# MoE narrow-expert path: 64-slot window, token-major gate and up projections, and a transpose of the product before the down projection

A Trainium2 kernel in raw Bass, reviewed for correctness before it was run.

## The reference

~~~python
import math
import jax, jax.numpy as jnp
from jax import lax
import numpy as np
D_MODEL = 2048
BATCH = 1
SEQ = 256
DEPTH = 1
DEC_BATCH = 8
DEC_SEQ = 4
PAST_LEN = 2048
PAGE_SIZE = 128
SSD_HEAD_DIM = 64
SSD_INNER = D_MODEL
SSD_HEADS = SSD_INNER // SSD_HEAD_DIM
SSD_GROUPS = 4
SSD_HEADS_PER_GROUP = SSD_HEADS // SSD_GROUPS
SSD_STATE = 128
SSD_CONV = 4
SSD_CONV_CH = SSD_INNER + 2 * SSD_GROUPS * SSD_STATE
SSD_CHUNK = 128
CONF_CH = D_MODEL
CONF_KERNEL = 31
N_GROUPS = 4
EXPERTS_PER_GROUP = 8
N_EXPERTS = N_GROUPS * EXPERTS_PER_GROUP
TOP_K_IN_GROUP = 2
D_FF_EXPERT = D_MODEL // 8
IN_SPLITS = (SSD_INNER, SSD_CONV_CH, SSD_HEADS, 2 * CONF_CH, D_MODEL, D_MODEL)
IN_COLS = sum(IN_SPLITS)
EPS = 1e-6
kernel_name = "hybrid_ssd_conformer_hmoe_adaln_step"
def _rmsnorm(x, g):
    x32 = x.astype(jnp.float32)
    y = x32 * lax.rsqrt(jnp.mean(x32 * x32, axis=-1, keepdims=True) + EPS)
    return (y * g.astype(jnp.float32)).astype(x.dtype)
def _layernorm(x, g, b):
    x32 = x.astype(jnp.float32)
    mu = jnp.mean(x32, axis=-1, keepdims=True)
    var = jnp.mean(jnp.square(x32 - mu), axis=-1, keepdims=True)
    y = (x32 - mu) * lax.rsqrt(var + EPS)
    return (y * g.astype(jnp.float32) + b.astype(jnp.float32)).astype(x.dtype)
def _split(a, sizes):
    idx = np.cumsum(sizes)[:-1].tolist()
    return jnp.split(a, idx, axis=-1)
def _causal_dwconv(u, prev, w, b):
    k = w.shape[0]
    padded = jnp.concatenate([prev.astype(u.dtype), u], axis=1)
    out = lax.conv_general_dilated(
        padded, w[:, None, :].astype(u.dtype), window_strides=(1,), padding='VALID',
        dimension_numbers=('NWC', 'WIO', 'NWC'), feature_group_count=u.shape[-1])
    return out + b.astype(u.dtype), padded[:, padded.shape[1] - (k - 1):]
def _ssd(x, dt, a, bm, cm, s0):
    f32 = jnp.float32
    dtype = x.dtype
    bsz, t, g, k, p = x.shape
    n = bm.shape[-1]
    L = SSD_CHUNK if t % SSD_CHUNK == 0 else t
    nc = t // L
    x = x.astype(f32).reshape(bsz, nc, L, g, k, p)
    dt = dt.astype(f32).reshape(bsz, nc, L, g, k)
    bm = bm.astype(f32).reshape(bsz, nc, L, g, n)
    cm = cm.astype(f32).reshape(bsz, nc, L, g, n)
    acum = jnp.cumsum(dt * a.astype(f32), axis=2)
    causal = jnp.tril(jnp.ones((L, L), dtype=bool))[None, None, :, :, None, None]
    seg = acum[:, :, :, None] - acum[:, :, None, :]
    decay = jnp.exp(jnp.where(causal, seg, -jnp.inf))
    cb = jnp.einsum('bcign,bcjgn->bcijg', cm, bm)
    m = cb[..., None] * decay * dt[:, :, None]
    y = jnp.einsum('bcijgk,bcjgkp->bcigkp', m, x)
    w_end = jnp.exp(acum[:, :, -1:] - acum) * dt
    local = jnp.einsum('bclgn,bclgk,bclgkp->bcgkpn', bm, w_end, x)
    chunk_decay = jnp.exp(acum[:, :, -1])
    def step(s, inp):
        dec, loc = inp
        return dec[..., None, None] * s + loc, s
    s_last, s_prev = lax.scan(step, s0.astype(f32),
                              (jnp.moveaxis(chunk_decay, 1, 0), jnp.moveaxis(local, 1, 0)))
    s_prev = jnp.moveaxis(s_prev, 0, 1)
    y = y + jnp.einsum('bclgn,bcgkpn->bclgkp', cm, s_prev) * jnp.exp(acum)[..., None]
    return y.reshape(bsz, t, g, k, p).astype(dtype), s_last.astype(dtype)
def _hier_moe(h, w_gr, b_gr, w_er, b_er, w_gate, w_up, w_down):
    f32 = jnp.float32
    bsz, t, d = h.shape
    hf = h.reshape(bsz * t, d)
    g_prob = jax.nn.softmax((hf @ w_gr + b_gr).astype(f32), axis=-1)
    g_top, g_idx = lax.top_k(g_prob, 1)
    e_logit = (hf @ w_er + b_er).astype(f32).reshape(-1, N_GROUPS, EXPERTS_PER_GROUP)
    e_logit = jnp.take_along_axis(e_logit, g_idx[:, :, None], axis=1)[:, 0]
    e_top, e_idx = lax.top_k(jax.nn.softmax(e_logit, axis=-1), TOP_K_IN_GROUP)
    e_top = e_top / jnp.sum(e_top, axis=-1, keepdims=True)
    within = jnp.sum(jax.nn.one_hot(e_idx, EXPERTS_PER_GROUP, dtype=f32) * e_top[..., None], axis=1)
    gate = (jax.nn.one_hot(g_idx[:, 0], N_GROUPS, dtype=f32) * g_top)[:, :, None] * within[:, None, :]
    gate = gate.reshape(-1, N_EXPERTS).astype(h.dtype)
    hidden = jax.nn.silu(jnp.einsum('td,edf->tef', hf, w_gate)) * jnp.einsum('td,edf->tef', hf, w_up)
    out = jnp.einsum('tef,efd->td', hidden * gate[:, :, None], w_down)
    return out.reshape(bsz, t, d)
def _layer(x, c, ssm0, sconv0, cconv0, norm_mix_g, norm_ffn_g, w_ada, b_ada, w_in,
           ssd_conv_w, ssd_conv_b, ssd_dt_bias, ssd_a_log, ssd_d, ssd_norm_g, w_ssd_out,
           conf_conv_w, conf_conv_b, conf_ln_g, conf_ln_b, w_conf_out, w_o,
           w_group_router, b_group_router, w_expert_router, b_expert_router,
           w_exp_gate, w_exp_up, w_exp_down):
    bsz, t, _ = x.shape
    G, K, P, N = SSD_GROUPS, SSD_HEADS_PER_GROUP, SSD_HEAD_DIM, SSD_STATE
    mod = jax.nn.silu(c) @ w_ada + b_ada
    sh1, sc1, g1, sh2, sc2, g2 = jnp.split(mod[:, None, :], 6, axis=-1)
    h = _rmsnorm(x, norm_mix_g) * (1 + sc1) + sh1
    z, xbc, dt_raw, glu_in, gate_ssd, gate_conf = _split(h @ w_in, IN_SPLITS)
    xbc, sconv_new = _causal_dwconv(xbc, sconv0, ssd_conv_w, ssd_conv_b)
    xbc = jax.nn.silu(xbc)
    xs, bm, cm = _split(xbc, (SSD_INNER, G * N, G * N))
    xs = xs.reshape(bsz, t, G, K, P)
    bm = bm.reshape(bsz, t, G, N)
    cm = cm.reshape(bsz, t, G, N)
    dt = jax.nn.softplus(dt_raw.astype(jnp.float32) + ssd_dt_bias.astype(jnp.float32)).reshape(bsz, t, G, K)
    a = -jnp.exp(ssd_a_log.astype(jnp.float32)).reshape(G, K)
    y, s_last = _ssd(xs, dt, a, bm, cm, ssm0.reshape(bsz, G, K, P, N))
    y = y + ssd_d.reshape(G, K, 1).astype(y.dtype) * xs
    y = y.reshape(bsz, t, G, K * P) * jax.nn.silu(z.reshape(bsz, t, G, K * P))
    y = _rmsnorm(y, ssd_norm_g.reshape(G, K * P))
    ssd_branch = y.reshape(bsz, t, SSD_INNER) @ w_ssd_out
    u_a, u_g = jnp.split(glu_in, 2, axis=-1)
    u = u_a * jax.nn.sigmoid(u_g)
    v, cconv_new = _causal_dwconv(u, cconv0, conf_conv_w, conf_conv_b)
    v = jax.nn.silu(_layernorm(v, conf_ln_g, conf_ln_b))
    conf_branch = v @ w_conf_out
    mixed = (jax.nn.sigmoid(gate_ssd) * ssd_branch + jax.nn.sigmoid(gate_conf) * conf_branch) @ w_o
    x = x + g1 * mixed
    h2 = _rmsnorm(x, norm_ffn_g) * (1 + sc2) + sh2
    x = x + g2 * _hier_moe(h2, w_group_router, b_group_router, w_expert_router, b_expert_router,
                           w_exp_gate, w_exp_up, w_exp_down)
    return x, s_last.reshape(bsz, SSD_HEADS, P, N), sconv_new, cconv_new
def _trunk(x, c, ssm, sconv, cconv, weights, final_norm_g):
    ssm_out, sconv_out, cconv_out = [], [], []
    for l in range(DEPTH):
        x, s1, s2, s3 = _layer(x, c, ssm[l], sconv[l], cconv[l], *[w[l] for w in weights])
        ssm_out.append(s1)
        sconv_out.append(s2)
        cconv_out.append(s3)
    return (_rmsnorm(x, final_norm_g), jnp.stack(ssm_out), jnp.stack(sconv_out), jnp.stack(cconv_out))
def setup_inputs(seed: int = 0) -> dict:
    key = jax.random.key(seed)
    ks = iter(jax.random.split(key, 40))
    def nrm(shape, scale):
        return jax.random.normal(next(ks), shape, jnp.float32) * scale
    dt0 = jnp.exp(jax.random.uniform(next(ks), (DEPTH, SSD_HEADS), jnp.float32,
                                     minval=math.log(1e-3), maxval=math.log(1e-1)))
    inp = {
        "x_prompt": nrm((BATCH, SEQ, D_MODEL), 1.0),
        "x_sample": nrm((DEC_BATCH, DEC_SEQ, D_MODEL), 1.0),
        "c_prompt": nrm((BATCH, D_MODEL), 1.0),
        "c_sample": nrm((DEC_BATCH, D_MODEL), 1.0),
        "state_ssm": nrm((DEPTH, DEC_BATCH, SSD_HEADS, SSD_HEAD_DIM, SSD_STATE), 0.1),
        "state_ssd_conv": nrm((DEPTH, DEC_BATCH, SSD_CONV - 1, SSD_CONV_CH), 1.0),
        "state_conf_conv": nrm((DEPTH, DEC_BATCH, CONF_KERNEL - 1, CONF_CH), 0.5),
        "norm_mix_g": 1.0 + nrm((DEPTH, D_MODEL), 0.02),
        "norm_ffn_g": 1.0 + nrm((DEPTH, D_MODEL), 0.02),
        "w_ada": nrm((DEPTH, D_MODEL, 6 * D_MODEL), 0.5 * D_MODEL ** -0.5),
        "b_ada": nrm((DEPTH, 6 * D_MODEL), 0.02),
        "w_in": nrm((DEPTH, D_MODEL, IN_COLS), D_MODEL ** -0.5),
        "ssd_conv_w": nrm((DEPTH, SSD_CONV, SSD_CONV_CH), SSD_CONV ** -0.5),
        "ssd_conv_b": nrm((DEPTH, SSD_CONV_CH), 0.02),
        "ssd_dt_bias": dt0 + jnp.log(-jnp.expm1(-dt0)),
        "ssd_a_log": jnp.log(jax.random.uniform(next(ks), (DEPTH, SSD_HEADS), jnp.float32, minval=1.0, maxval=16.0)),
        "ssd_d": 1.0 + nrm((DEPTH, SSD_HEADS), 0.1),
        "ssd_norm_g": 1.0 + nrm((DEPTH, SSD_INNER), 0.02),
        "w_ssd_out": nrm((DEPTH, SSD_INNER, D_MODEL), SSD_INNER ** -0.5),
        "conf_conv_w": nrm((DEPTH, CONF_KERNEL, CONF_CH), CONF_KERNEL ** -0.5),
        "conf_conv_b": nrm((DEPTH, CONF_CH), 0.02),
        "conf_ln_g": 1.0 + nrm((DEPTH, CONF_CH), 0.02),
        "conf_ln_b": nrm((DEPTH, CONF_CH), 0.02),
        "w_conf_out": nrm((DEPTH, CONF_CH, D_MODEL), CONF_CH ** -0.5),
        "w_o": nrm((DEPTH, D_MODEL, D_MODEL), D_MODEL ** -0.5),
        "w_group_router": nrm((DEPTH, D_MODEL, N_GROUPS), D_MODEL ** -0.5),
        "b_group_router": nrm((DEPTH, N_GROUPS), 0.01),
        "w_expert_router": nrm((DEPTH, D_MODEL, N_EXPERTS), D_MODEL ** -0.5),
        "b_expert_router": nrm((DEPTH, N_EXPERTS), 0.01),
        "w_exp_gate": nrm((DEPTH, N_EXPERTS, D_MODEL, D_FF_EXPERT), D_MODEL ** -0.5),
        "w_exp_up": nrm((DEPTH, N_EXPERTS, D_MODEL, D_FF_EXPERT), D_MODEL ** -0.5),
        "w_exp_down": nrm((DEPTH, N_EXPERTS, D_FF_EXPERT, D_MODEL), D_FF_EXPERT ** -0.5),
        "final_norm_g": 1.0 + nrm((D_MODEL,), 0.02),
    }
    return inp
def reference(x_prompt, x_sample, c_prompt, c_sample, state_ssm, state_ssd_conv, state_conf_conv,
              norm_mix_g, norm_ffn_g, w_ada, b_ada, w_in, ssd_conv_w, ssd_conv_b, ssd_dt_bias,
              ssd_a_log, ssd_d, ssd_norm_g, w_ssd_out, conf_conv_w, conf_conv_b, conf_ln_g,
              conf_ln_b, w_conf_out, w_o, w_group_router, b_group_router, w_expert_router,
              b_expert_router, w_exp_gate, w_exp_up, w_exp_down, final_norm_g):
    weights = (norm_mix_g, norm_ffn_g, w_ada, b_ada, w_in, ssd_conv_w, ssd_conv_b, ssd_dt_bias,
               ssd_a_log, ssd_d, ssd_norm_g, w_ssd_out, conf_conv_w, conf_conv_b, conf_ln_g,
               conf_ln_b, w_conf_out, w_o, w_group_router, b_group_router, w_expert_router,
               b_expert_router, w_exp_gate, w_exp_up, w_exp_down)
    bp = x_prompt.shape[0]
    dtp = x_prompt.dtype
    ssm_p0 = jnp.zeros((DEPTH, bp, SSD_HEADS, SSD_HEAD_DIM, SSD_STATE), dtp)
    sconv_p0 = jnp.zeros((DEPTH, bp, SSD_CONV - 1, SSD_CONV_CH), dtp)
    cconv_p0 = jnp.zeros((DEPTH, bp, CONF_KERNEL - 1, CONF_CH), dtp)
    y_prompt, ssm_p, sconv_p, cconv_p = _trunk(x_prompt, c_prompt, ssm_p0, sconv_p0, cconv_p0,
                                               weights, final_norm_g)
    y_sample, ssm_s, sconv_s, cconv_s = _trunk(x_sample, c_sample, state_ssm, state_ssd_conv,
                                               state_conf_conv, weights, final_norm_g)
    return (y_prompt, y_sample, ssm_p, sconv_p, cconv_p, ssm_s, sconv_s, cconv_s)
_drawn_inputs = setup_inputs
def setup_inputs(seed=0):
    import zlib
    import numpy as np
    out = dict(_drawn_inputs(seed))
    spreads = {}
    factors = {'norm_ffn_g': 6.142,
     'ssd_d': 4.783,
     'ssd_norm_g': 8.0,
     'conf_conv_b': 5.803,
     'conf_ln_g': 8.0,
     'conf_ln_b': 8.0,
     'b_group_router': 64.0,
     'b_expert_router': 8.0,
     'final_norm_g': 7.515}
    for name, (base, spread) in spreads.items():
        noise = np.random.default_rng([zlib.crc32(name.encode()), seed]).standard_normal(out[name].shape)
        drawn = base * np.exp(spread * noise) if base else spread * noise
        out[name] = __import__('jax').numpy.asarray(drawn.astype(out[name].dtype))
    for name, factor in factors.items():
        out[name] = (out[name] * factor).astype(out[name].dtype)
    return out
~~~

## The kernel before

This version passed the check below.

Parts that the change does not touch are left out, as marked.

~~~python
from contextlib import ExitStack, contextmanager, nullcontext
import concourse.bass as bass
from concourse import mybir
F32 = mybir.dt.float32
I32 = mybir.dt.int32
ALU = mybir.AluOpType
ACT = mybir.ActivationFunctionType
AX_X = mybir.AxisListType.X
ds = bass.ds
P = 128
D = 2048
KC = D // P
NP = 256
NB, NL = 8, 4
NS = NB * NL
T = NP + NS
NSEQ = 1 + NB
XC = 3072 // P
H = 32
G = 4
HD = 64
CK = 31
SK = 4
NE = 32
NG = 4
EG = 8
EPS = 1e-6
SLOTS = 2 * T
WIN = 128
UC = 256
RING = 4
TOK = [(0, P), (P, P), (NP, NS)]
Z0, X0, DT0, GLU0 = 0, D, D + 3072, D + 3072 + H
GS0, GC0 = GLU0 + 2 * D, GLU0 + 3 * D
GLU_N, XBC_N = 4, 3
MIXED = "pappappappap"
PHASES = [("ada", 4, "aaaa"), ("glu", 2, MIXED), ("gc", 1, MIXED), ("z1", 1, "papapapa"), ("co", 1, MIXED),
          ("xbc", 3, "pppp"), ("z2", 1, "pppp"), ("gs", 2, "pppp"), ("so", 1, MIXED), ("wo", 1, "papapapapapapapa")]
def phase_uses(name):
    steps, units = {n: (s, u) for n, s, u in PHASES}[name]
    return {**{b: steps * units.count("p") // 2 for b in range(4)},
            **{b: steps * units.count("a") // 2 for b in range(4, 8)}}
class Count:
    def __init__(self, sem):
        self.sem, self.n, self.off = sem, 0, 0
    def mark(self, ins):
        ins.then_inc(self.sem, 1)
        self.n += 1
    def wait(self, eng, back=0):
        eng.wait_ge(self.sem, self.off + self.n - back)
    def link(self, eng, ins):
        self.mark(ins)
        self.wait(eng)
    @contextmanager
    def loop(self, i, trips, per):
        start = self.n
        self.off = i * per
        yield
        assert self.n == start + per, self.n - start
        self.n, self.off = start + trips * per, 0
USES = [
    ("x", {0: 4, 1: 4, 2: 4, 3: 4}), ("c", {4: 1}), ("vec", {5: 1, 6: 1}), ("cst", {4: 4, 5: 4, 6: 4, 7: 4}),
    ("n1", {4: 1}), ("ada", phase_uses("ada")), ("glu", phase_uses("glu")), ("tail", {4: 1, 5: 1, 6: 1, 7: 1}),
    ("gc", phase_uses("gc")), ("ln", {4: 1}), ("z1", phase_uses("z1")), ("lnsq", {5: 1}), ("dt", {6: 1}),
    ("co", phase_uses("co")), ("cum", {7: 1}), ("sst", {4: 1, 5: 1}), ("xbc", phase_uses("xbc")),
    ("z2", phase_uses("z2")), ("xtail", {4: 2, 5: 2, 6: 1, 7: 1}), ("ssd", {0: 32, 1: 32, 2: 20, 3: 20, 4: 16, 5: 16, 6: 16, 7: 16}),
    ("gn", {4: 1, 5: 1, 6: 1, 7: 1}), ("so", phase_uses("so")),
    ("wo", phase_uses("wo")), ("n2", {4: 1}), ("route", {5: 1, 6: 1, 7: 1}),
    ("gates", {0: 1, 1: 1, 2: 1, 3: 1}), ("gather", {b: 8 for b in range(6)}),
# ... lines 70 to 79 left out
def hybrid_step(nc, a, o):
    with ExitStack() as ctx:
        def sb(name, shape, dt=F32):
            return ctx.enter_context(nc.sbuf_tensor(name, shape, dt))
        def sem(name):
            return ctx.enter_context(nc.semaphore(name))
        ring = sb("ring", [P, RING, KC, UC])
        xT = sb("xT", [P, KC, T])
        hT = sb("hT", [P, KC, T])
        ident = sb("ident", [P, P])
        ones = sb("ones", [P, P])
        upper = sb("upper", [P, P])
# ... lines 92 to 107 left out
        WORK = 24000
# ... lines 109 to 122 left out
        BIG = KC * T
# ... lines 124 to 127 left out
        TMP = BIG + XC * T + BIG
# ... lines 129 to 183 left out
        htok = carve(t, 2, 3 * P); t += 2 * 3 * P
        gwin = carve(rt, T)
        sil = carve(rt + T, 2, T)
        hid = carve(rt + 3 * T, 2, T)
        assert rt + 5 * T <= WORK
        hwin = hT[:, :, 0:2 * WIN].rearrange("p k (two w) -> p two k w", two=2)
        t = KC * SLOTS
        wr = carve(t, KC, 36); t += KC * 36
# ... lines 192 to 207 left out
        bank = [ctx.enter_context(nc.psum_tensor(f"bank{b}", [P, 512], F32)) for b in range(8)]
        slot_loaded = [sem(f"slot_loaded{s}") for s in range(RING)]
        bank_ready = [sem(f"bank_ready{b}") for b in range(8)]
        bank_free = [sem(f"bank_free{b}") for b in range(8)]
        base = uses_before()
        def use(name, b, k=0):
            return base[name][b] + 1 + k
        pool = Count(sem("pool_step"))
        dve = Count(sem("dve_step"))
        act = Count(sem("act_step"))
        S = {n: sem(n) for n in (
            "consts_ready x_loaded c_loaded v_loaded vrow_zero small_loaded cst_loaded usamp_ready silu_c c_ready "
            "squares_ready mean_ready root_ready h_ready conv_ready y_fin vsamp_ready tail_ready tail_out "
            "v_ready gc_ready centred wdt_loaded dt_abs dt_exp dt_log one_plus dta_ready w_arg w_exp w_ready a_exp sst_loaded "
            "xpad_ready acc_ready acc_free xbc_ready xtail_ready xrow_ready xtail_out bst_ready xst_ready "
            "ud_ready dax_ready seg_ready exp_ready m_ready xw_ready bexp_ready dec_free scaled sf_out "
            "y_done x_used scale_ready hn_ready hs_ready gsq_ready gmean_ready groot_ready gn_ready y_ready merged x_mid "
            "wr_loaded logits_ready gexp eexp gates_ready cnt_ready meta_ready sort_ready ys_zero "
            "win_ready g_ready u_done sil_ready hid_ready d_ready ys_done wide_ready wide_free "
            "part_zero sf_free moe_ready out_rows out_done pads_zero state_copy tail_rows e_arg pooled vb_free").split()}
        s0_loaded = [sem(f"s0_loaded{p}") for p in range(2)]
        st_out = [sem(f"st_out{p}") for p in range(2)]
        w_ada = a["w_ada"][0].rearrange("(k p) n -> p k n", p=P)
        w_in = a["w_in"][0].rearrange("(k p) n -> p k n", p=P)
        w_co = a["w_conf_out"][0].rearrange("(k p) n -> p k n", p=P)
        w_so = a["w_ssd_out"][0].rearrange("(k p) n -> p k n", p=P)
        w_o = a["w_o"][0].rearrange("(k p) n -> p k n", p=P)
        wg_e = a["w_exp_gate"][0].rearrange("e (k p) n -> p e k n", p=P)
        wu_e = a["w_exp_up"][0].rearrange("e (k p) n -> p e k n", p=P)
        wd_e = a["w_exp_down"][0].rearrange("e (f p) n -> p e f n", p=P)
        (y_p, y_s, ssm_p, sconv_p, cconv_p, ssm_s, sconv_s, cconv_s) = o
        s0_d = a["state_ssm"][0].rearrange("b (c h) q n -> (h q) c b n", h=2)
        s1_d = ssm_s[0].rearrange("b (c h) q n -> (h q) c b n", h=2)
        ssm_pd = ssm_p[0, 0].rearrange("(c h) q n -> (h q) c n", h=2)
        def bc(ap, *dims):
            shape = list(ap.shape)
            for d_ in dims:
                ap = ap.unsqueeze(len(shape))
                shape.append(d_)
            return ap.broadcast_to(shape)
        def vec(tile, at, n=KC):
            return vcol[:, tile * P + at:tile * P + at + n]
        B_ADA, G_MIX, G_FFN = vec(0, 0, 96), vec(0, 96), vec(0, 112)
        CONV_B, SSD_G, CONF_B = vec(1, 0, XC), vec(1, 24), vec(1, 40)
        LN_G, LN_B, FIN_G = vec(1, 56), vec(1, 72), vec(1, 88)
# ... lines 253 to 255 left out
        VIEWS = {"gc": (w_in, GC0), "co": (w_co, 0), "z1": (w_in, Z0), "z2": (w_in, Z0 + D // 2), "xbc": (w_in, X0), "gs": (w_in, GS0),
# ... lines 257 to 263 left out
        MOE_R = rnd
        def place(units, u):
# ... lines 266 to 269 left out
            return n, 4 + n % 2, n // 2, many // 2
        def steps_of(eng, steps):
            return eng.Fori(0, steps) if steps > 1 else nullcontext(0)
        block = ctx.enter_context(nc.Block())
        @block.sync
        def _(sp):
# ... lines 276 to 362 left out
            stream(9)
            sp.wait_ge(S["merged"], KC)
            sp.wait_ge(bank_ready[3], use("wo", 3, 3))
            sp.dma_start(wr[:, :, 0:NG], a["w_group_router"][0].rearrange("(k p) n -> p k n", p=P),
# ... lines 367 to 400 left out
        def _(gp):
# ... lines 402 to 436 left out
            with gp.Fori(0, G) as g:
                for k in range(4):
# ... lines 439 to 457 left out
                    gp.tensor_tensor(s0[:, par], s0[:, par], bc(dec, P), ALU.mult).then_inc(S["scaled"], 1)
            gp.wait_ge(S["merged"], KC)
            gp.wait_ge(bank_ready[3], use("wo", 3, 3))
            for b in (6, 7):
# ... lines 462 to 470 left out
        def _(ac):
# ... lines 472 to 483 left out
            for half in range(2):
# ... lines 485 to 487 left out
                ac.dma_start(dcol[HD * half:HD * half + HD, :],
                             a["ssd_d"][0].rearrange("(c h) -> h c", h=2)[half:half + 1].broadcast_to([HD, KC]),
                             allow_slow_non_contiguous=True).then_inc(S["small_loaded"], 16)
            ac.dma_start(rows_bc[:, 0], a["ssd_dt_bias"].broadcast_to([P, H])).then_inc(S["small_loaded"], 16)
            ac.dma_start(rows_bc[:, 1], a["ssd_a_log"].broadcast_to([P, H])).then_inc(S["small_loaded"], 16)
            ac.dma_start(rbias[:, 0:NG], a["b_group_router"].broadcast_to([P, NG])).then_inc(S["small_loaded"], 16)
            ac.dma_start(rbias[:, NG:36], a["b_expert_router"].broadcast_to([P, NE])).then_inc(S["small_loaded"], 16)
            ac.sem_inc(S["sil_ready"], 1)
            ac.sem_inc(S["xbc_ready"], 1)
            ac.wait_ge(bank_ready[4], use("c", 4))
            ac.activation(cT.rearrange("p k n -> p (k n)"), bank[4][:, 0:KC * NSEQ], ACT.Silu).then_inc(bank_free[4], 1)
            def walk(name, part, on_unit=None):
                steps, units = {n: (s_, u_) for n, s_, u_ in PHASES}[name]
                na = units.count("a")
                def modulation(i, n):
                    b = 6 + n % 2
                    ac.wait_ge(bank_ready[b], i * (na // 2) + use(name, b, n // 2))
                    for j in range(2):
                        c = i * (2 * na) + (2 * (ada0[name] + n) + j)
                        ins = ac.activation(mod[:, ds(c, 1)].rearrange("p k n -> p (k n)"),
                                            bank[b][:, NSEQ * j:NSEQ * (j + 1)], ACT.Identity, bias=vcol[:, ds(c, 1)])
                    ins.then_inc(bank_free[b], 1)
                with steps_of(ac, steps) as i:
                    owed = None
                    for u, kind in enumerate(units):
                        n, b, k, per = place(units, u)
                        if kind == "a":
                            ac.wait_ge(bank_ready[b], i * per + use(name, b, k))
                            ac.wait_ge(bank_ready[b + 2], i * per + (use(name, b + 2, k) - 1))
                            for q in range(4):
                                rows = slice(32 * q, 32 * q + NSEQ)
                                ins = ac.activation(part[rows, n % 2], bank[b][rows, 0:UC], ACT.Copy)
                            ins.then_inc(bank_free[b], 1)
                        elif on_unit:
                            on_unit(i, n)
# ... lines 523 to 542 left out
            def modulate_prompt(n, shift):
                ac.wait_ge(S["scale_ready"], n + 1)
                for c in range(KC):
                    if c % 4 == 0:
                        ac.wait_ge(S["hn_ready"], 4 * n + c // 4 + 1)
                    ac.activation(hT[:, c, 0:NP], hT[:, c, 0:NP], ACT.Identity, scale=scaleA[:, c, 0:1],
                                  bias=mod[:, shift + c, 0:1]).then_inc(S["h_ready"], 1)
# ... lines 550 to 581 left out
            for c in range(KC):
                if c % 4 == 0:
                    ac.wait_ge(S["v_ready"], c // 4 + 1)
                ac.activation(vb[:, c], vb[:, c], ACT.Silu, bias=LN_B[:, c:c + 1], scale=LN_G[:, c:c + 1]).then_inc(
                    S["vb_free"], 1)
            ac.wait_ge(S["small_loaded"], 96)
# ... lines 588 to 595 left out
            with ac.Fori(0, XBC_N) as i:
                for c in range(8):
                    ac.wait_ge(S["acc_ready"], i * 8 + c + 1)
                    ac.activation(xbcT[:, ds(i * 8 + c, 1), 0:NP].rearrange("p k n -> p (k n)"), acc[:, c % 2],
                                  ACT.Silu, bias=vcol[:, ds(P + i * 8 + c, 1)]).then_inc(S["xbc_ready"], 1)
            ac.wait_ge(S["xpad_ready"], 1)
            ac.activation(xbcT[:, :, NP:T], tmps, ACT.Silu).then_inc(S["xbc_ready"], 1)
            def xtail_rows():
                for n in range(6):
# ... lines 605 to 629 left out
            with ac.Fori(0, G) as g:
                for k in range(4):
# ... lines 632 to 650 left out
                    ac.wait_ge(bank_ready[4], g * 4 + (use("ssd", 4) + k))
                    ac.wait_ge(S["y_done"], g * 4 + (k + 1))
                    ac.sem_inc(S["x_used"], 1)
                    ac.activation(vb[:, ds(g * 4 + k, 1)].rearrange("p k n -> p (k n)"), bank[4][:, 0:T],
                                  ACT.Sigmoid).then_inc(bank_free[4], 1)
            ac.wait_ge(S["y_done"], KC)
            for q in range(4):
                ac.activation(hT[:, 4 * q:4 * q + 4], zb[:, 4 * q:4 * q + 4], ACT.Square).then_inc(S["gsq_ready"], 1)
            for q in range(4):
                ac.wait_ge(S["gmean_ready"], q + 1)
                ac.activation(grs[:, q], grs[:, q], ACT.Sqrt).then_inc(S["groot_ready"], 1)
            for q in range(4):
                ac.wait_ge(bank_ready[4 + q], use("gn", 4 + q))
            ac.wait_ge(S["part_zero"], 3)
            walk("so", part_mix)
            walk("wo", part_mix)
            ac.wait_ge(S["merged"], KC)
            square(xT, sq, ("x_mid", 4))
            root(3)
            modulate_prompt(1, 3 * KC)
# ... lines 671 to 675 left out
                ac.wait_ge(bank_ready[4 + c % 2], use("gather", 4 + c % 2, c // 2))
                if c >= 2:
                    ac.wait_ge(bank_ready[2 * (c % 2) + 1], use("gather", 2 * (c % 2) + 1, c // 2 - 1))
                ac.activation(htok[:, c % 2, 0:2 * P], bank[4 + c % 2][:, 0:2 * P], ACT.Copy)
                ac.activation(htok[0:NS, c % 2, 2 * P:3 * P], bank[4 + c % 2][0:NS, 2 * P:3 * P], ACT.Copy).then_inc(
                    bank_free[4 + c % 2], 1)
            with ac.Fori(0, 8) as i:
                for k in range(4):
                    ac.wait_ge(S["g_ready"], i * 4 + (k + 1))
                    ac.wait_ge(S["hid_ready"], i * 4 + (k + 1))
                    n_pairs = ac.value_load(meta_i[0:1, 0, ds(i * 4 + k, 1)], min_val=0, max_val=T)
                    with ac.If(n_pairs > WIN):
                        ac.activation(sil[:, 0], bank[4][:, 0:T], ACT.Silu)
                        ac.activation(sil[:, 1], bank[6][:, 0:T], ACT.Silu).then_inc(S["sil_ready"], 1)
                    with ac.Else():
                        ac.activation(sil[:, :, 0:WIN], bank[4][:, 0:2 * WIN].rearrange("p (f w) -> p f w", f=2),
                                      ACT.Silu).then_inc(S["sil_ready"], 1)
            for c in range(KC):
                for b in range(2):
                    n = (3, 2)[b]
                    bb = 4 + 2 * (c % 2) + b
                    ac.wait_ge(bank_ready[bb], use("unsort", bb, c // 2))
                    if c >= 2:
                        ac.wait_ge(bank_ready[(c - 2) % 4], use("unsort", (c - 2) % 4, (c - 2) // 4))
                    if b == 0:
                        ac.activation(ytok[:, c % 2, 0:3 * P], bank[bb][:, 0:3 * P], ACT.Copy).then_inc(bank_free[bb], 1)
                    else:
                        ac.activation(ytok[:, c % 2, 3 * P:4 * P], bank[bb][:, 0:P], ACT.Copy)
                        ac.activation(ytok[0:HD, c % 2, 4 * P:5 * P], bank[bb][0:HD, P:2 * P], ACT.Copy).then_inc(
                            bank_free[bb], 1)
            square(xT, hT, ("moe_ready", 4))
            root(4)
# ... lines 708 to 716 left out
        def _(pe):
            def fill(name, b, k=0):
                pe.wait_ge(bank_free[b], use(name, b, k) - 1)
            def project(name, rhs=None, before=None):
# ... lines 721 to 731 left out
                with steps_of(pe, steps) as i:
                    owed = None
                    for u, kind in enumerate(units):
# ... lines 735 to 739 left out
                        if kind == "p":
                            for j in range(2):
                                c = 2 * n + j
                                b = c % 4
                                pe.wait_ge(bank_free[b], i * per + (use(name, b, c // 4) - 1))
                                for kk in range(KC):
                                    mm = nc.tensor.matmul(bank[b][:, 0:T], ring[:, s, kk, j * P:(j + 1) * P], rhs[:, kk],
                                                          start=(kk == 0), stop=(kk == KC - 1))
# ... lines 748 to 800 left out
            pe.wait_ge(S["h_ready"], KC)
            pe.wait_ge(S["hs_ready"], 4)
            project("glu", hT)
            for j in range(2):
# ... lines 805 to 833 left out
            R = NB * (SK - 1)
# ... lines 835 to 842 left out
            def xtail_to_rows(u):
# ... lines 844 to 846 left out
                R = (SK - 1) * (1 + NB)
# ... lines 848 to 926 left out
            for q in range(G):
                pe.wait_ge(S["gsq_ready"], q + 1)
                ones_sum("gn", hT, 4 + q, range(4 * q, 4 * q + 4))
            pe.wait_ge(S["y_ready"], 1)
            project("so", zb)
            pe.wait_ge(S["merged"], KC)
            project("wo", gb)
            ones_sum("n2", sq, 4, range(KC), squares=8)
            pe.wait_ge(S["wr_loaded"], 32)
            fill("route", 5)
            for q, (t0, rows) in enumerate(TOK):
                if q == 2:
                    pe.wait_ge(S["hs_ready"], 8)
                for k in range(KC):
                    if q == 0 and k % 4 == 0:
# ... lines 942 to 959 left out
            nc.tensor.matmul(bank[7][:, 96:128], cntb[0:NE], strict[0:NE, 0:NE], start=True, stop=True)
            nc.tensor.matmul(bank[7][:, 128:160], cntb[0:NE], ident[0:NE, 0:NE], start=True, stop=True).then_inc(
                bank_ready[7], 1)
            pe.wait_ge(S["sort_ready"], 1)
# ... lines 964 to 970 left out
            def to_rows(c):
                b = 4 + c % 2
                fill("gather", b, c // 2)
                for q, (t0, rows) in enumerate(TOK):
                    mm = nc.tensor.transpose(bank[b][0:rows, q * P:(q + 1) * P], hT[:, c, t0:t0 + rows], ident[:])
                mm.then_inc(bank_ready[b], 1)
            to_rows(0)
# ... lines 978 to 993 left out
            with pe.Fori(0, 8) as i:
                for k in range(4):
# ... lines 996 to 999 left out
                    w_gate, w_up = ring[:, slots[0]], ring[:, slots[1]]
                    w_down = ring[:, slots[2]].rearrange("p k n -> p (k n)").rearrange("p (f n) -> p f n", f=2)
                    pe.wait_ge(slot_loaded[slots[0]], landed[0])
                    pe.wait_ge(S["win_ready"], i * 4 + (k + 1))
                    pe.wait_ge(S["sil_ready"], i * 4 + (k + 1))
                    with pe.If(n_pairs > WIN):
                        w0 = pe.value_load(meta_i[0:1, 2, ds(i * 4 + k, 1)], min_val=0, max_val=SLOTS - T)
                        for n, (w, done, gone) in enumerate(((w_gate, "g_ready", "sil_ready"), (w_up, "u_done", "hid_ready"))):
                            if n:
                                pe.wait_ge(slot_loaded[slots[1]], landed[1])
                                pe.wait_ge(S["hid_ready"], i * 4 + (k + 1))
                            for f in range(2):
                                for kk in range(KC):
                                    mm = nc.tensor.matmul(bank[4 + n + 2 * f][:, 0:T], w[:, kk, f * P:(f + 1) * P],
                                                          hs[:, kk, ds(w0, T)], start=(kk == 0), stop=(kk == KC - 1))
                            mm.then_inc(S[done], 1)
                        pe.wait_ge(slot_loaded[slots[2]], landed[2])
                        pe.wait_ge(S["hid_ready"], i * 4 + (k + 2))
                        pe.wait_ge(S["ys_done"], i * 4 + (k + 1))
                        for c in range(KC):
                            if c >= 4:
                                pe.wait_ge(S["wide_free"], i * 64 + (16 * k + c - 3))
                            for f in range(2):
                                mm = nc.tensor.matmul(bank[c % 4][:, 0:T], w_down[:, f, c * P:(c + 1) * P], hid[:, f],
                                                      start=(f == 0), stop=(f == 1))
                            mm.then_inc(S["wide_ready"], 1)
                        pe.sem_inc(S["d_ready"], 1)
                    with pe.Else():
                        for n, (w, done) in enumerate(((w_gate, "g_ready"), (w_up, "u_done"))):
                            if n:
                                pe.wait_ge(slot_loaded[slots[1]], landed[1])
                                pe.wait_ge(S["hid_ready"], i * 4 + (k + 1))
                            for f in range(2):
                                for kk in range(KC):
                                    mm = nc.tensor.matmul(bank[4 + n][:, f * WIN:(f + 1) * WIN], w[:, kk, f * P:(f + 1) * P],
                                                          hwin[:, k % 2, kk], start=(kk == 0), stop=(kk == KC - 1))
                            mm.then_inc(S[done], 1)
                        pe.wait_ge(slot_loaded[slots[2]], landed[2])
                        pe.wait_ge(S["hid_ready"], i * 4 + (k + 2))
                        pe.wait_ge(S["ys_done"], i * 4 + (k + 1))
                        for c in range(KC):
                            for f in range(2):
                                mm = nc.tensor.matmul(bank[c // 4][:, (c % 4) * WIN:(c % 4 + 1) * WIN],
                                                      w_down[:, f, c * P:(c + 1) * P], hid[:, f, 0:WIN],
                                                      start=(f == 0), stop=(f == 1))
                        mm.then_inc(S["d_ready"], 1)
                        pe.sem_inc(S["wide_ready"], 16)
            pe.wait_ge(S["ys_done"], NE + 1)
            PT = [(P * j, min(P, SLOTS - P * j)) for j in range(5)]
            for j, (s_, n) in enumerate(PT):
                b = 4 + j % 2
                fill("pt", b, j // 2)
                for q, (t0, rows) in enumerate(TOK):
                    mm = nc.tensor.transpose(bank[b][0:n, t0:t0 + rows], pm[0:rows, q, s_:s_ + n], ident[0:rows, 0:rows])
                mm.then_inc(bank_ready[b], 1)
            def y_rows(c):
                for half, tiles in ((0, PT[0:3]), (1, PT[3:5])):
                    b = 4 + 2 * (c % 2) + half
                    fill("unsort", b, c // 2)
                    for m, (s_, n) in enumerate(tiles):
                        mm = nc.tensor.transpose(bank[b][0:n, m * P:(m + 1) * P], ys[:, c, s_:s_ + n], ident[:])
                    mm.then_inc(bank_ready[b], 1)
            y_rows(0)
# ... lines 1063 to 1077 left out
            for n in range(12):
# ... lines 1079 to 1081 left out
                for j in range(4):
                    mm = nc.tensor.transpose(bank[b][0:rows, j * P:(j + 1) * P], xT[:, 4 * c4 + j, t0:t0 + rows], ident[:])
                mm.then_inc(bank_ready[b], 1)
        @block.vector
        def _(ve):
            def flat(ap):
                return ap.rearrange("p k n -> p (k n)")
            def take(name, b, k=0):
                ve.wait_ge(bank_ready[b], use(name, b, k))
            ve.sem_inc(S["hid_ready"], 1)
            ve.sem_inc(S["ys_done"], 1)
            dve.mark(ve.memset(dt_tok[:], 0.0))
# ... lines 1094 to 1186 left out
            for q in range(4):
                v_ = vb[:, 4 * q:4 * q + 4]
                ve.tensor_tensor(v_, v_, rs[:].unsqueeze(1).broadcast_to([P, 4, T]), ALU.mult).then_inc(S["v_ready"], 1)
            take("dt", 6)
            ve.wait_ge(S["small_loaded"], 96)
# ... lines 1192 to 1243 left out
            with ve.Fori(0, XBC_N) as i:
                with dve.loop(i, XBC_N, 8 * 4):
                    for n in range(8):
# ... lines 1247 to 1256 left out
                        for k in range(SK):
# ... lines 1258 to 1262 left out
                            else:
# ... lines 1264 to 1267 left out
                                else:
                                    ins.then_inc(S["acc_ready"], 1)
            for b in range(4):
                ve.wait_ge(bank_free[b], use("xbc", b, 2 * XBC_N - 1))
# ... lines 1272 to 1284 left out
            with ve.Fori(0, G) as g:
                with dve.loop(g, G, 2 + 4 * 2):
# ... lines 1287 to 1298 left out
                    for k in range(4):
# ... lines 1300 to 1307 left out
                        for w, q, rows in ((0, 0, P), (1, 0, P), (2, 1, P), (3, 2, NS)):
                            ins = ve.tensor_tensor(xw[0:rows, w].rearrange("p (h q) -> p h q", h=2),
                                                   xtok[0:rows, q].rearrange("p (h q) -> p h q", h=2),
                                                   bc(wend[0:rows, w, ds(g * 8 + 2 * k, 2)], HD), ALU.mult)
                        ins.then_inc(S["xw_ready"], 1)
                        for h in range(2):
                            head = g * 8 + (2 * k + h)
                            ve.wait_ge(bank_ready[5 + h], g * 4 + (use("ssd", 5 + h) + k))
                            for q, (t0, rows) in enumerate(TOK):
                                ins = ve.tensor_scalar(mt[0:rows, h, t0:t0 + rows], bank[5 + h][0:rows, t0:t0 + rows],
                                                       acum[0:rows, q, ds(head, 1)], 0.0, ALU.subtract, ALU.min)
                            ins.then_inc(S["seg_ready"], 1)
                        for h in range(2):
                            head = g * 8 + (2 * k + h)
# ... lines 1322 to 1345 left out
            for q in range(G):
                take("gn", 4 + q)
                ve.tensor_scalar(grs[:, q], bank[4 + q][:, 0:T], 1.0 / (D // G), EPS, ALU.mult, ALU.add).then_inc(
                    S["gmean_ready"], 1)
            ve.wait_ge(S["y_done"], KC)
            for q in range(G):
                ve.wait_ge(S["groot_ready"], q + 1)
                ve.sem_inc(bank_free[4 + q], 1)
                dve.link(ve, ve.reciprocal(grs[:, q], grs[:, q]))
# ... lines 1355 to 1360 left out
            with ve.Fori(0, 2) as i:
                with dve.loop(i, 2, 8):
                    for c in range(8):
# ... lines 1364 to 1367 left out
                        ve.sem_inc(bank_free[b], 1)
                        ve.tensor_tensor(g_, g_, v_, ALU.add).then_inc(S["merged"], 1)
            def add_gated(b, c, gate, done):
                g_ = mod[:, ds(gate, 1)] if not isinstance(gate, int) else mod[:, gate:gate + 1]
# ... lines 1372 to 1381 left out
            with ve.Fori(0, 2) as i:
                with dve.loop(i, 2, 16):
                    for c in range(8):
                        b = c % 4
                        ve.wait_ge(bank_ready[b], i * 2 + (use("wo", b) + c // 4))
                        add_gated(b, i * 8 + c, i * 8 + (2 * KC + c), "x_mid")
            ve.wait_ge(S["x_mid"], KC)
            scales(G_FFN, 4 * KC)
            inv_rms("n2", 4, 3, D)
# ... lines 1391 to 1447 left out
            take("route", 6)
            dve.link(ve, ve.tensor_copy(cntb[0:NE], bank[6][0:NE, 0:1].broadcast_to([NE, P])))
            ve.sem_inc(bank_free[6], 1)
            ve.sem_inc(S["cnt_ready"], 1)
# ... lines 1452 to 1457 left out
            dve.mark(ve.tensor_copy(meta[:, 0, 0:NE], bank[7][:, 128:160]))
            dve.mark(ve.tensor_scalar(meta[:, 1, 0:NE], bank[7][:, 96:128], float(SLOTS - WIN), None, ALU.min))
            dve.link(ve, ve.tensor_scalar(meta[:, 2, 0:NE], bank[7][:, 96:128], float(SLOTS - T), None, ALU.min))
            ve.sem_inc(bank_free[7], 1)
# ... lines 1462 to 1468 left out
            for q, (t0, rows) in enumerate(TOK):
                def at_pair(out, s_, val=None):
                    ins = ve.tensor_scalar(out[0:rows, q] if out is not tq else tq[0:rows], iota_s[0:rows],
                                           s_[0:rows, q:q + 1], None if val is None else val[0:rows, q:q + 1],
                                           ALU.is_equal, *(() if val is None else (ALU.mult,)))
                    dve.link(ve, ins)
                at_pair(pm, sA)
                dve.mark(ve.scalar_tensor_tensor(out=pm[0:rows, q], in0=iota_s[0:rows], scalar=sB[0:rows, q:q + 1],
# ... lines 1477 to 1482 left out
            for b, dst in enumerate((gbc[:, 0:T], gbc[:, T:], ebc[:, 0:T], ebc[:, T:])):
                take("gates", b)
                ve.tensor_copy(dst, bank[b][:, 0:T]).then_inc(bank_free[b], 1)
            dve.mark(ve.memset(ys, 0.0))
            for c in range(KC):
                for half in range(2):
                    b = 2 * (c % 2) + half
                    take("gather", b, c // 2)
                    ve.tensor_copy(hs[:, c, T * half:T * (half + 1)], bank[b][:, 0:T]).then_inc(bank_free[b], 1)
            dve.wait(ve)
            for b in range(4):
                ve.wait_ge(bank_free[b], use("gather", b, 7))
            def window(e):
                w0 = ve.value_load(meta_i[0:1, 1, ds(e, 1)], min_val=0, max_val=SLOTS - WIN)
                return w0
            w_first = ve.value_load(meta_i[0:1, 1, 0:1], min_val=0, max_val=SLOTS - WIN)
            ve.tensor_copy(hwin[:, 0], hs[:, :, ds(w_first, WIN)]).then_inc(S["win_ready"], 1)
            with ve.Fori(0, 8) as i:
                with dve.loop(i, 8, 4 * 3):
                    for k in range(4):
                        nxt = ve.value_load(meta_i[0:1, 1, ds(i * 4 + (k + 1), 1)], min_val=0, max_val=SLOTS - WIN)
                        ve.wait_ge(S["u_done"], i * 4 + (k + 1))
                        ve.tensor_copy(hwin[:, (k + 1) % 2], hs[:, :, ds(nxt, WIN)]).then_inc(S["win_ready"], 1)
                        n_pairs = ve.value_load(meta_i[0:1, 0, ds(i * 4 + k, 1)], min_val=0, max_val=T)
                        wn = ve.value_load(meta_i[0:1, 1, ds(i * 4 + k, 1)], min_val=0, max_val=SLOTS - WIN)
                        ww = ve.value_load(meta_i[0:1, 2, ds(i * 4 + k, 1)], min_val=0, max_val=SLOTS - T)
                        mine = iota_e[:, ds(i * 4 + k, 1)]
                        count = dve.n
                        with ve.If(n_pairs > WIN):
                            dve.link(ve, ve.scalar_tensor_tensor(out=gwin, in0=ebc[:, ds(ww, T)], scalar=mine,
                                                                 in1=gbc[:, ds(ww, T)], op0=ALU.is_equal, op1=ALU.mult))
                            ve.wait_ge(S["u_done"], i * 4 + (k + 2))
                            dve.mark(ve.tensor_tensor(hid[:, 0], bank[5][:, 0:T], gwin, ALU.mult))
                            dve.link(ve, ve.tensor_tensor(hid[:, 1], bank[7][:, 0:T], gwin, ALU.mult))
                            ve.wait_ge(S["sil_ready"], i * 4 + (k + 2))
                            ve.tensor_tensor(hid, hid, sil, ALU.mult).then_inc(S["hid_ready"], 1)
                            ve.wait_ge(S["ys_done"], i * 4 + (k + 1))
                            for c in range(KC):
                                ve.wait_ge(S["wide_ready"], i * 64 + (16 * k + c + 1))
                                y_ = ys[:, c, ds(ww, T)]
                                ve.tensor_tensor(y_, y_, bank[c % 4][:, 0:T], ALU.add).then_inc(S["wide_free"], 1)
                            ve.wait_ge(S["wide_free"], i * 64 + 16 * (k + 1))
                            ve.sem_inc(S["ys_done"], 1)
                        n_after, dve.n = dve.n, count
                        with ve.Else():
                            dve.link(ve, ve.scalar_tensor_tensor(out=gwin[:, 0:WIN], in0=ebc[:, ds(wn, WIN)], scalar=mine,
                                                                 in1=gbc[:, ds(wn, WIN)], op0=ALU.is_equal, op1=ALU.mult))
                            ve.wait_ge(S["u_done"], i * 4 + (k + 2))
                            dve.mark(ve.tensor_tensor(hid[:, 0, 0:WIN], bank[5][:, 0:WIN], gwin[:, 0:WIN], ALU.mult))
                            dve.link(ve, ve.tensor_tensor(hid[:, 1, 0:WIN], bank[5][:, WIN:2 * WIN], gwin[:, 0:WIN], ALU.mult))
                            ve.wait_ge(S["sil_ready"], i * 4 + (k + 2))
                            ve.tensor_tensor(hid[:, :, 0:WIN], hid[:, :, 0:WIN], sil[:, :, 0:WIN], ALU.mult).then_inc(
                                S["hid_ready"], 1)
                            ve.wait_ge(S["ys_done"], i * 4 + (k + 1))
                            ve.wait_ge(S["d_ready"], i * 4 + (k + 1))
                            for q in range(4):
                                y_ = ys[:, 4 * q:4 * q + 4, ds(wn, WIN)]
                                ins = ve.tensor_tensor(y_, y_, bank[q][:].rearrange("p (c w) -> p c w", c=4), ALU.add)
                            ins.then_inc(S["ys_done"], 1)
                            ve.sem_inc(S["wide_free"], 16)
                        assert dve.n == n_after
            for j in range(5):
                n = min(P, SLOTS - P * j)
                take("pt", 4 + j % 2, j // 2)
                ve.tensor_copy(pt[0:n, j], bank[4 + j % 2][0:n, 0:T]).then_inc(bank_free[4 + j % 2], 1)
            for c in range(KC):
                take("unsort", c % 4, c // 4)
                add_gated(c % 4, c, 5 * KC + c, "moe_ready")
            ve.wait_ge(S["moe_ready"], KC)
            inv_rms("n3", 4, 4, D)
            for c in range(KC):
                ve.scalar_tensor_tensor(out=xT[:, c], in0=xT[:, c], scalar=FIN_G[:, c:c + 1], in1=rs[:],
                                        op0=ALU.mult, op1=ALU.mult).then_inc(S["y_fin"], 1)
_OUTS = [
    (1, NP, D), (NB, NL, D), (1, 1, H, HD, P), (1, 1, SK - 1, 3072), (1, 1, CK - 1, D),
    (1, NB, H, HD, P), (1, NB, SK - 1, 3072), (1, NB, CK - 1, D),
]
def kernel(**inputs):
# ... lines 1561 to 1566 left out
    for name, x in inputs.items():
        x = _np.ascontiguousarray(x)
        arrays[f"in_{name}"] = x
        a[name] = nc.dram_tensor(f"in_{name}", x.shape, _mybir.dt.from_np(x.dtype), kind="ExternalInput").ap()
    outs = [nc.dram_tensor(f"out_{i}", shape, _mybir.dt.float32, kind="ExternalOutput").ap()
# ... lines 1572 to 1576 left out
~~~

## The change

Most experts receive few pairs, so the narrow window shrinks from 128 to 64 slots. The window becomes the stationary operand and the expert weights stream past it. The two halves of the hidden width land on partitions 0–63 and 64–127 of one bank, so the two column tiles can run side by side. One Silu and one multiply then cover both halves, a single PE transpose brings the product back to feature-major layout, and the pair gate is applied on the way into `hid`. Experts with more than 64 pairs keep the wide path, which gains only the increments that keep the new semaphores in step.

~~~diff
--- before.py
+++ after.py
@@ -25,9 +25,9 @@
 NG = 4
 EG = 8
 EPS = 1e-6
 SLOTS = 2 * T
-WIN = 128
+WIN = 64
 UC = 256
 RING = 4
 TOK = [(0, P), (P, P), (NP, NS)]
 Z0, X0, DT0, GLU0 = 0, D, D + 3072, D + 3072 + H
@@ -50,8 +50,11 @@
         eng.wait_ge(self.sem, self.off + self.n - back)
     def link(self, eng, ins):
         self.mark(ins)
         self.wait(eng)
+    def skip(self, eng, n):
+        eng.sem_inc(self.sem, n)
+        self.n += n
     @contextmanager
     def loop(self, i, trips, per):
         start = self.n
         self.off = i * per
@@ -220,9 +223,9 @@
             "squares_ready mean_ready root_ready h_ready conv_ready y_fin vsamp_ready tail_ready tail_out "
             "v_ready gc_ready centred wdt_loaded dt_abs dt_exp dt_log one_plus dta_ready w_arg w_exp w_ready a_exp sst_loaded "
             "xpad_ready acc_ready acc_free xbc_ready xtail_ready xrow_ready xtail_out bst_ready xst_ready "
             "ud_ready dax_ready seg_ready exp_ready m_ready xw_ready bexp_ready dec_free scaled sf_out "
-            "y_done x_used scale_ready hn_ready hs_ready gsq_ready gmean_ready groot_ready gn_ready y_ready merged x_mid "
+            "y_done x_used prod_ready prod_turned scale_ready hn_ready hs_ready gsq_ready gmean_ready groot_ready gn_ready y_ready merged x_mid "
             "wr_loaded logits_ready gexp eexp gates_ready cnt_ready meta_ready sort_ready ys_zero "
             "win_ready g_ready u_done sil_ready hid_ready d_ready ys_done wide_ready wide_free "
             "part_zero sf_free moe_ready out_rows out_done pads_zero state_copy tail_rows e_arg pooled vb_free").split()}
         s0_loaded = [sem(f"s0_loaded{p}") for p in range(2)]
@@ -687,10 +690,9 @@
                     with ac.If(n_pairs > WIN):
                         ac.activation(sil[:, 0], bank[4][:, 0:T], ACT.Silu)
                         ac.activation(sil[:, 1], bank[6][:, 0:T], ACT.Silu).then_inc(S["sil_ready"], 1)
                     with ac.Else():
-                        ac.activation(sil[:, :, 0:WIN], bank[4][:, 0:2 * WIN].rearrange("p (f w) -> p f w", f=2),
-                                      ACT.Silu).then_inc(S["sil_ready"], 1)
+                        ac.activation(sil[:, 0, 0:P], bank[4][:, 0:P], ACT.Silu).then_inc(S["sil_ready"], 1)
             for c in range(KC):
                 for b in range(2):
                     n = (3, 2)[b]
                     bb = 4 + 2 * (c % 2) + b
@@ -1023,25 +1025,28 @@
                                 mm = nc.tensor.matmul(bank[c % 4][:, 0:T], w_down[:, f, c * P:(c + 1) * P], hid[:, f],
                                                       start=(f == 0), stop=(f == 1))
                             mm.then_inc(S["wide_ready"], 1)
                         pe.sem_inc(S["d_ready"], 1)
+                        pe.sem_inc(S["prod_turned"], 1)
                     with pe.Else():
                         for n, (w, done) in enumerate(((w_gate, "g_ready"), (w_up, "u_done"))):
                             if n:
                                 pe.wait_ge(slot_loaded[slots[1]], landed[1])
                                 pe.wait_ge(S["hid_ready"], i * 4 + (k + 1))
-                            for f in range(2):
-                                for kk in range(KC):
-                                    mm = nc.tensor.matmul(bank[4 + n][:, f * WIN:(f + 1) * WIN], w[:, kk, f * P:(f + 1) * P],
-                                                          hwin[:, k % 2, kk], start=(kk == 0), stop=(kk == KC - 1))
+                            for kk in range(KC):
+                                for f in range(2):
+                                    mm = nc.tensor.matmul(bank[4 + n][f * WIN:(f + 1) * WIN, 0:P], hwin[:, k % 2, kk],
+                                                          w[:, kk, f * P:(f + 1) * P], start=(kk == 0), stop=(kk == KC - 1))
                             mm.then_inc(S[done], 1)
+                        pe.wait_ge(S["prod_ready"], i * 4 + (k + 1))
+                        nc.tensor.transpose(bank[6][:, 0:P], sil[:, 1, 0:P], ident[:]).then_inc(S["prod_turned"], 1)
                         pe.wait_ge(slot_loaded[slots[2]], landed[2])
                         pe.wait_ge(S["hid_ready"], i * 4 + (k + 2))
                         pe.wait_ge(S["ys_done"], i * 4 + (k + 1))
                         for c in range(KC):
                             for f in range(2):
-                                mm = nc.tensor.matmul(bank[c // 4][:, (c % 4) * WIN:(c % 4 + 1) * WIN],
-                                                      w_down[:, f, c * P:(c + 1) * P], hid[:, f, 0:WIN],
+                                mm = nc.tensor.matmul(bank[c // 4][:, (c % 4) * P:(c % 4 + 1) * P],
+                                                      w_down[:, f, c * P:(c + 1) * P], hid[:, f, 0:P],
                                                       start=(f == 0), stop=(f == 1))
                         mm.then_inc(S["d_ready"], 1)
                         pe.sem_inc(S["wide_ready"], 16)
             pe.wait_ge(S["ys_done"], NE + 1)
@@ -1494,8 +1499,9 @@
                 ve.wait_ge(bank_free[b], use("gather", b, 7))
             def window(e):
                 w0 = ve.value_load(meta_i[0:1, 1, ds(e, 1)], min_val=0, max_val=SLOTS - WIN)
                 return w0
+            dve.link(ve, ve.memset(hid, 0.0))
             w_first = ve.value_load(meta_i[0:1, 1, 0:1], min_val=0, max_val=SLOTS - WIN)
             ve.tensor_copy(hwin[:, 0], hs[:, :, ds(w_first, WIN)]).then_inc(S["win_ready"], 1)
             with ve.Fori(0, 8) as i:
                 with dve.loop(i, 8, 4 * 3):
@@ -1515,8 +1521,9 @@
                             dve.mark(ve.tensor_tensor(hid[:, 0], bank[5][:, 0:T], gwin, ALU.mult))
                             dve.link(ve, ve.tensor_tensor(hid[:, 1], bank[7][:, 0:T], gwin, ALU.mult))
                             ve.wait_ge(S["sil_ready"], i * 4 + (k + 2))
                             ve.tensor_tensor(hid, hid, sil, ALU.mult).then_inc(S["hid_ready"], 1)
+                            ve.sem_inc(S["prod_ready"], 1)
                             ve.wait_ge(S["ys_done"], i * 4 + (k + 1))
                             for c in range(KC):
                                 ve.wait_ge(S["wide_ready"], i * 64 + (16 * k + c + 1))
                                 y_ = ys[:, c, ds(ww, T)]
@@ -1527,20 +1534,23 @@
                         with ve.Else():
                             dve.link(ve, ve.scalar_tensor_tensor(out=gwin[:, 0:WIN], in0=ebc[:, ds(wn, WIN)], scalar=mine,
                                                                  in1=gbc[:, ds(wn, WIN)], op0=ALU.is_equal, op1=ALU.mult))
                             ve.wait_ge(S["u_done"], i * 4 + (k + 2))
-                            dve.mark(ve.tensor_tensor(hid[:, 0, 0:WIN], bank[5][:, 0:WIN], gwin[:, 0:WIN], ALU.mult))
-                            dve.link(ve, ve.tensor_tensor(hid[:, 1, 0:WIN], bank[5][:, WIN:2 * WIN], gwin[:, 0:WIN], ALU.mult))
                             ve.wait_ge(S["sil_ready"], i * 4 + (k + 2))
-                            ve.tensor_tensor(hid[:, :, 0:WIN], hid[:, :, 0:WIN], sil[:, :, 0:WIN], ALU.mult).then_inc(
-                                S["hid_ready"], 1)
+                            ve.tensor_tensor(sil[:, 1, 0:P], bank[5][:, 0:P], sil[:, 0, 0:P], ALU.mult).then_inc(
+                                S["prod_ready"], 1)
+                            ve.wait_ge(S["prod_turned"], i * 4 + (k + 1))
+                            ve.tensor_tensor(hid[:, :, 0:WIN], bank[6][:, 0:P].rearrange("p (f w) -> p f w", f=2),
+                                             gwin[:, 0:WIN].unsqueeze(1).broadcast_to([P, 2, WIN]), ALU.mult).then_inc(
+                                                 S["hid_ready"], 1)
                             ve.wait_ge(S["ys_done"], i * 4 + (k + 1))
                             ve.wait_ge(S["d_ready"], i * 4 + (k + 1))
                             for q in range(4):
                                 y_ = ys[:, 4 * q:4 * q + 4, ds(wn, WIN)]
-                                ins = ve.tensor_tensor(y_, y_, bank[q][:].rearrange("p (c w) -> p c w", c=4), ALU.add)
+                                ins = ve.tensor_tensor(y_, y_, bank[q][:].rearrange("p (c w) -> p c w", c=4)[:, :, 0:WIN], ALU.add)
                             ins.then_inc(S["ys_done"], 1)
                             ve.sem_inc(S["wide_free"], 16)
+                            dve.skip(ve, 2)
                         assert dve.n == n_after
             for j in range(5):
                 n = min(P, SLOTS - P * j)
                 take("pt", 4 + j % 2, j // 2)
~~~

## The check

The check is the build for the chip, then a run in the instruction-level simulator with its race detector on. The run must end, and the outputs must be finite and agree with the reference within bounds. The ways it can end:

A. it passes
B. a data race: two accesses to the same memory (SBUF, PSUM or DRAM) that nothing orders, a PSUM bank conflict among them
C. a semaphore race: a wait that different increments can meet, or an increment or clear that is not ordered with a wait and can change what the wait sees
D. deadlock or hang: instructions wait on each other for ever, whether the build finds the cycle, the simulator stops, or the run times out
E. NaN or inf turns up in an output or on the way
F. wrong values: finite, but they differ from the reference by more than the check allows
G. a read of memory that was never written or still holds another tile's data, or an access out of bounds
H. the build refuses the kernel: no space, an operand or instruction that the hardware rules do not allow, or a check of the builder such as low-precision accumulation
I. the chip stops the program with an error

## The review, before the run

Below, e = i*4+k is the expert index.

**Layout.** Gate and up write `bank[4 + n][f * WIN:(f + 1) * WIN, 0:P]`, so row f*64+w, column j holds hidden unit f*128+j of slot w. All 128 partitions of columns 0:128 are written before ACT or DVE reads them. The transpose gives `bank[6][j, f*64+w]`, which `"p (f w) -> p f w"` splits correctly. `w_down[:, f, ...]` uses the same f*128+p order. The gate row broadcasts over f.

**Interleaved accumulation groups.** The f=0 and f=1 groups are open together in one bank, each with its own `start`. The Trainium skill's PSUM page says a start clears bits only in the quadrants written. M=64 at partition 0 covers quadrants 0–1, and at partition 64 quadrants 2–3, so neither group clears the other. Output at a non-zero start partition appears to have precedent: ACT already reads adaLN partials at `32 * q`. PE completes in order, so the increment on the last f=1 matmul covers f=0.

**bank[4].** PE waits `sil_ready >= e+1`, with one initial increment from ACT, so the previous Silu has read the bank.

**bank[5].** PE waits `hid_ready >= e+1`. The product read precedes the previous `hid` write, so the bank is free.

**bank[6].** The transpose overwrites what DVE read for e-1. PE already waited `hid_ready` for that expert before its down projection. If e-1 was wide, ACT's read is covered by `sil_ready`. A wide expert after a narrow one is covered by the same `hid_ready` wait.

**sil.** ACT writes `sil[:, 0]` only after `hid_ready >= e+1`, which follows the last product read. DVE writes `sil[:, 1, 0:P]`, and PE reads it after `prod_ready >= e+1`. The next writer follows `prod_turned` and `hid_ready`, on either branch.

**hid.** The down projection reads 128 columns while only 64 are rewritten. `dve.link(ve, ve.memset(hid, 0.0))` defines the rest, and a wide expert leaves finite values there. The matching output columns are dropped by `[:, :, 0:WIN]`. The memset follows every `take("gather", ...)`, so PE's earlier reads of aliased scratch have completed. Each rewrite follows `d_ready` or all sixteen `wide_ready` increments.

**Banks 0–3.** Sixteen chunks of 128 columns fill four banks exactly. PE waits `ys_done >= e+1` before overwriting them.

**Counts.**
- `prod_ready` and `prod_turned` rise once per expert on both branches, so waits for e+1 need every earlier increment. Each has one incrementing engine.
- `dve` steps: wide is link, mark, link = 3. Narrow is link plus `dve.skip(ve, 2)` = 3. The assert on `n_after` and the 12 per trip both hold.
- Two more semaphores bring the visible total to about 122.

**Deadlock.** The narrow chain is gate, Silu, up, product, transpose, `hid`, down, add. DVE's earlier `hwin` copy needs only `u_done >= e+1`. No wait points backwards.

**Window bounds.** The start is clamped to 512 and the window is 64 wide, inside 576 slots. Any expert with at most 64 pairs is covered after clamping, and the `is_equal` mask removes neighbours. `hwin` uses hT columns 0:128, double-buffered as before.

**Engine rules.** Each DVE instruction has one PSUM input, everything is fp32, and matmul outputs stay within a bank.

**Least trust.** The wide branch now starts at 65 pairs instead of 129. There `pe.sem_inc(S["d_ready"], 1)` is not tied to completion of the last matmul. If the omitted load stream frees the weight slot on that count, a wide expert could race with the reload. The average load is 576/32 = 18 pairs, and a moderate routing skew suggests a maximum near 50, so the branch is probably not taken. Second is a group check in the simulator stricter than quadrants.

Chances: A 0.80, B 0.06, C 0.03, D 0.02, E 0.01, F 0.03, G 0.02, H 0.03, I 0.00.

Forecast: A

## The result

The version passed the check.

## Which parts matter

Each of these was run through the same check:

- the change without its part at lines 691 to 1027 (from `ac.activation(sil[:, :, 0:WIN], bank[4][:, 0:2 * WIN].rearrange("p (f `) of the kernel before: gave wrong values ("output 0 (1, 256, 2048): relative error 1.000e+00 (under 2e-2 is asked for); farthest at (0, 173, 491): 11.289031982421875 for -79.17814636230469 / output 1 (8, 4, 2048): relative error 9.968e-01 (under 2e-2 is asked for); farthest at (5, 3, 1852): 38.97952651977539 for -35.761844635009766 / output 2 (1, 1, 32, 64, 128): relative error 1.072e-05 (under 2e-2 is asked for); farthest at (0, 0, 13, 62, 74): 1.1178194284439087 for 1.1178492307662964")
- the change without its part at lines 1032 to 1043 (from `for f in range(2):`) of the kernel before: deadlocked ("DeadlockException: Deadlock detected! / simulate(): machine quiescent with 6 timeline(s) still parked — deadlock: /   core 0 I-12592: parked on SemWait { wait: SyncWait { sync_type: semaphore, id: 178, ant_name: Some("prod_turned"), wait_mode: sem_ge_reg, wait_value: None, wait_reg: Some("DVE_tmp_12308") }, receive_overhead_ns: 7 }")
- the change without its part at lines 1531 to 1543 (from `dve.mark(ve.tensor_tensor(hid[:, 0, 0:WIN], bank[5][:, 0:WIN], gwin[:,`) of the kernel before: was refused by the build ("AssertionError: tensor_tensor free size mismatch: AP[0] has 256 elements per partition, AP[2] has 512 elements per partition /   line 1580, in kernel: hybrid_step(nc, a, outs) /   line 1090, in hybrid_step: @block.vector")

## Why

Below, e = i*4+k, and "narrow" means an expert for which `n_pairs > WIN` is false.

**The three engines change one data layout together.** Gate and up now leave a token-major block in which row f*64+w, column j holds hidden unit f*128+j of slot w. The runs with a part left out show how tightly the pieces are tied.
- With the old ACT lines, `sil[:, :, 0:WIN]` receives two 64-column halves, while the product still reads `sil[:, 0, 0:P]`. Columns 64 to 127 of that operand then do not come from this gate. The run ended with relative errors of 1.000e+00 and 9.968e-01 on outputs 0 and 1.
- With the old PE lines, no narrow trip raises `prod_turned`. DVE parks at `ve.wait_ge(S["prod_turned"], i * 4 + (k + 1))`, which stands before its write of `hid`. The old PE code goes from the up projection to `pe.wait_ge(S["hid_ready"], i * 4 + (k + 2))`, which only that write can satisfy. The report names `prod_turned` and a DVE register.
- With the old DVE lines, the add pairs a 4×64 slice of `ys` with a whole bank, and the build refuses 256 elements against 512. The slice `[:, :, 0:WIN]` removes that mismatch.

**Two accumulation groups are open in one bank.** The kk-outer loop interleaves f=0 and f=1, each with its own `start=(kk == 0)`. Their outputs are `bank[4 + n][f * WIN:(f + 1) * WIN, 0:P]`, partitions 0–63 and 64–127, so they touch disjoint 32-partition quadrants. The Trainium skill's PSUM page says a start clears written-bits only over the quadrants its matmul writes. In this loop order, halves in different columns of the same quadrants, as before the change, would lose the first partial sum of f=0 (not run).

**Banks and scratch are reused only after a wait.**
- PE refills `bank[4]` only after `sil_ready >= e+1`.
- PE refills `bank[5]` only after `hid_ready >= e+1`.
- The `bank[6]` transpose of e follows PE's own wait for the `hid` write of e-1, which, where e-1 is narrow, read that bank.
- DVE rewrites `sil[:, 1, 0:P]` only after waiting out the `prod_turned` of the preceding transpose.

**Counts hold.** `prod_ready` and `prod_turned` rise once per expert on either branch. DVE steps are link, mark, link in the wide branch and link plus `dve.skip(ve, 2)` in the narrow one, 3 each and 12 per trip. Without the skip, `assert dve.n == n_after` would stop the build (not run). The skip's increments cannot stand in for an unfinished instruction: the one counted narrow step is a `link`, already waited on.

**Stale columns are discarded.** The down projection reads `hid[:, f, 0:P]`, but only 64 columns per half are rewritten. The rest comes from `dve.link(ve, ve.memset(hid, 0.0))` or from an earlier wide expert, and its output columns are never added to `ys`. No run removes the memset, so whether the scratch would otherwise have held finite data is not known.

**What the evidence does not settle.** The first run also dropped the wide branch's `pe.sem_inc(S["prod_turned"], 1)`. Had a wide expert come before a narrow one, the later wait would have stayed one short and hung, yet that run ended. So in the checked data no narrow expert follows a wide one. The new wide-branch increments, and wide-to-narrow reuse, are therefore argued from the code only.

## On a chip

The PSUM page reports quadrant-wise clearing of written-bits as measured on trn2, so the two interleaved groups rest on more than the simulator. The wide branch's bare `pe.sem_inc(S["d_ready"], 1)`, unchanged here, is not attached to the last matmul, and that page warns that sequencer increments are not completion signals. The one wait on `d_ready` shown, in the narrow branch, also needs that expert's own increment, which is attached to its last matmul. Whether the lines left out rely on the bare one is not shown, and nothing shown settles it for the chip.

## The review in hindsight

The forecast was right. The deciding steps were the quadrant argument for the two open groups, the bank-by-bank waits, and the count of 3 DVE steps per branch.

Two steps were thinner than they read. The `dve.skip` check matched totals but did not ask whether the added increments could satisfy a wait meant for an unfinished DVE instruction. They cannot, because the single counted narrow step is a `link`. The precedent offered for outputs at a non-zero start partition, ACT reading at `32 * q`, shows a reader and not the matmul that writes there.

The guess that the wide branch is "probably not taken" came from an estimate of routing skew. The run without the ACT part supports it in part: no narrow expert follows a wide one, though trailing wide experts remain possible.

## What to carry to other kernels

When a change alters the layout of an intermediate, follow it through every engine that touches it: the three removals here gave wrong values, a deadlock and a build refusal. Before interleaving two accumulation groups in one bank, each with its own `start`, check that their outputs lie in different 32-partition quadrants. When a branch adds or drops steps, match every counting semaphore on both sides of the branch, and ask whether the checked data ever enters the rarer side.
